# A change to a kernel

A Trainium2 kernel in Tile for eight cores. Each change is traced through the code before it is run; then its result is given, and at the end why.

## The inputs

From the reference program:

~~~python
D_MODEL = 1024
BATCH = 1
SEQ = 2048
DEPTH = 1
D_MIX = D_MODEL
D_POOL = D_MIX // 4
POOL_WINDOWS = (2, 4, 8, 16)
N_POOL_GROUPS = len(POOL_WINDOWS)
POOL_GROUP = D_POOL // N_POOL_GROUPS
D_CONF = 3 * D_MIX // 8
D_SCONV = D_MIX - D_POOL - D_CONF
CONF_KERNEL = 31
SCONV_KERNEL = 3
D_IN = D_POOL + 2 * D_CONF + 3 * D_SCONV
N_MEM = 256
XATTN_HEADS = 4
XATTN_HEAD_DIM = D_MODEL // XATTN_HEADS
D_FF = 2816
FFN_CONV_KERNEL = 3
EPS = 1e-6
kernel_name = "hybrid_pool_conformer_shortconv_trunk"
_drawn_inputs = setup_float32
def setup_float32(seed: int = 0) -> dict:
    key = jax.random.key(0)
    ks = jax.random.split(key, 26)
    f32 = jnp.float32
    def nrm(k, shape, scale):
        return jax.random.normal(k, shape, f32) * scale
    def gain(k, shape):
        return 1.0 + 0.05 * jax.random.normal(k, shape, f32)
    L, D = DEPTH, D_MODEL
    return {
        "x": nrm(ks[0], (BATCH, SEQ, D), 1.0),
        "mem": nrm(ks[1], (BATCH, N_MEM, D), 1.0),
        "mem_norm": gain(ks[2], (D,)),
        "mix_pre_norm": gain(ks[3], (L, D)),
        "mix_post_norm": gain(ks[4], (L, D)),
        "w_in": nrm(ks[5], (L, D, D_IN), D ** -0.5),
        "pool_maps": nrm(ks[6], (L, N_POOL_GROUPS, POOL_GROUP, POOL_GROUP), POOL_GROUP ** -0.5),
        "pool_scale": gain(ks[7], (L, D_POOL)),
        "conf_dw_w": nrm(ks[8], (L, CONF_KERNEL, D_CONF), CONF_KERNEL ** -0.5),
        "conf_dw_b": nrm(ks[9], (L, D_CONF), 0.01),
        "conf_ln_g": gain(ks[10], (L, D_CONF)),
        "conf_ln_b": nrm(ks[11], (L, D_CONF), 0.01),
        "sconv_w": nrm(ks[12], (L, SCONV_KERNEL, D_SCONV), SCONV_KERNEL ** -0.5),
        "w_out": nrm(ks[13], (L, D_MIX, D), D_MIX ** -0.5),
        "xattn_pre_norm": gain(ks[14], (L, D)),
        "xattn_post_norm": gain(ks[15], (L, D)),
        "xattn_wq": nrm(ks[16], (L, D, D), D ** -0.5),
        "xattn_wk": nrm(ks[17], (L, D, D), D ** -0.5),
        "xattn_wv": nrm(ks[18], (L, D, D), D ** -0.5),
        "xattn_wo": nrm(ks[19], (L, D, D), D ** -0.5),
        "ffn_pre_norm": gain(ks[20], (L, D)),
        "ffn_post_norm": gain(ks[21], (L, D)),
        "ffn_w_up": nrm(ks[22], (L, D, 2 * D_FF), D ** -0.5),
        "ffn_conv_w": nrm(ks[23], (L, FFN_CONV_KERNEL, 2 * D_FF), FFN_CONV_KERNEL ** -0.5),
        "ffn_w_down": nrm(ks[24], (L, D_FF, D), D_FF ** -0.5),
    }
def setup_float32(seed=0):
    import zlib
    import numpy as np
    out = dict(_drawn_inputs(seed))
    spreads = {}
    factors = {'conf_dw_b': 8.0, 'conf_ln_g': 2.757, 'conf_ln_b': 23.153, 'pool_scale': 4.475}
    for name, (base, spread) in spreads.items():
        noise = np.random.default_rng([zlib.crc32(name.encode()), seed]).standard_normal(out[name].shape)
        drawn = base * np.exp(spread * noise) if base else spread * noise
        out[name] = __import__('jax').numpy.asarray(drawn.astype(out[name].dtype))
    for name, factor in factors.items():
        out[name] = (out[name] * factor).astype(out[name].dtype)
    return out
def setup_inputs():
    return {k: jnp.asarray(v).astype(jnp.bfloat16) for k, v in setup_float32(0).items()}
~~~

## The kernel

This version passes the check below.

~~~python
import numpy as np
import concourse.bass as bass
import concourse.tile as tile
from concourse import mybir
from concourse.libnrt import (
    PhysicalAddress,
    get_dma_mask_from_physical,
    logical_to_physical_core_id,
)
from concourse.masks import make_identity
BF = mybir.dt.bfloat16
F32 = mybir.dt.float32
ACT = mybir.ActivationFunctionType
ALU = mybir.AluOpType
AX = mybir.AxisListType
ET = mybir.EngineType
EPS = 1e-6
LNEXP = "natural_log_exp_and_others"
SILU = "silu_and_others"
def input_shard_spec():
    return {
        "mem": (None, "hbm", None),
        "xattn_wq": (None, None, ("core_a", "core_b")),
        "xattn_wk": (None, None, ("core_a", "core_b")),
        "xattn_wv": (None, None, ("core_a", "core_b")),
        "xattn_wo": (None, ("core_a", "core_b"), None),
    }
def core_table():
    t = np.zeros((8, 128, 64), np.float32)
    t[:, :, 0] = 1.0
    t[0, :, 0] = 0.0
    for m in range(2):
        for p in range(128):
            w = (2, 4, 8, 16)[m * 2 + p // 64]
            t[:, p, 2 + m] = 1.0 / w
            for j in range(16):
                t[:, p, 8 + m * 16 + j] = 1.0
                t[0, p, 8 + m * 16 + j] = w / min(j + 1, w)
    for c in range(1, 8):
        t[c, :, 48 + c - 1] = 1.0
    return t
def gather_route(arm):
    rank = arm.logical % 8
    first = logical_to_physical_core_id(arm.logical - rank, arm.pa.node_id & 1, trn_type="TRN2")
    to = PhysicalAddress.from_phys(first)
    return rank, to, get_dma_mask_from_physical(arm.pa.phys, first)
def kernel(tc, ins, outs):
    nc = tc.nc
    out = outs[0]
    x_in = ins["x"]
    table = nc.inline_tensor(core_table(), name="core_tab")
    pid = nc.sync.partition_id()
    vscr = nc.dram_tensor("vscr", [385, 288], BF)
    with tc.sbuf_pool(name="const", bufs=1) as cp, \
            tc.sbuf_pool(name="big", bufs=1) as bp, \
            tc.sbuf_pool(name="work", bufs=2) as wp, \
            tc.psum_pool(name="psz", bufs=4) as pz, \
            tc.psum_pool(name="psy", bufs=4) as py, \
            tc.manual_schedule(engines={ET.PE, ET.SP, ET.Activation, ET.DVE, ET.Pool}):
        def T(name, shape, dt=BF, pool=wp, **k):
            return pool.tile(shape, dt, name=name, **k)
        def bank(tag, shape=(128, 512), dt=F32):
            return (pz if tag == "z" else py).tile(list(shape), dt, name="ps" + tag, tag=tag)
        nc.scalar.preload_act_table_set(LNEXP)
        w_in = ins["w_in"][0, :, :].rearrange("(k p) c -> p k c", p=128)
        base = pid * 256
        xs = [cp.tile([128, 1024], BF, name=f"x{i}") for i in range(2)]
        xh = cp.tile([32, 1024], BF, name="xhalo", tag="t2k", bufs=4)
        tab = cp.tile([128, 64], F32, name="tab")
        st0 = cp.tile([8, 128], BF, name="st0")
        st1 = cp.tile([128, 128], BF, name="st1")
        st2 = cp.tile([128, 128], BF, name="st2")
        st3 = cp.tile([44, 128], BF, name="st3")
        cwr = cp.tile([96, 128], BF, name="cwr")
        ident = cp.tile([128, 128], BF, name="ident")
        ones = cp.tile([128, 128], BF, name="ones")
        epst = cp.tile([128, 1], F32, name="epst")
        zrow = cp.tile([1, 288], BF, name="zrow")
        mapsd = cp.tile([128, 2, 128], BF, name="mapsd")
        nc.vector.memset(ones[:], 1.0)
        nc.vector.memset(epst[:], EPS)
        nc.vector.memset(st1[:], 0.0)
        nc.vector.memset(cwr[:], 0.0)
        nc.vector.memset(zrow[:], 0.0)
        nc.vector.memset(st2[:], 0.0)
        nc.vector.memset(mapsd[:], 0.0)
        make_identity(nc, ident[:])
        def rows(dst, r0, src, n, eng=nc.gpsimd):
            eng.dma_start(out=dst[r0:r0 + n, :], in_=src.rearrange("(r c) -> r c", c=128))
        win = {}
        for nm in "gapcxb":
            win[nm] = bp.tile([128, 8, 384], BF, name=f"win_{nm}", tag="wz", bufs=8)
        def load_win(nm, c0, n, k0=0, k1=8, eng=nc.sync):
            eng.dma_start(out=win[nm][:, k0:k1, :n], in_=w_in[:, k0:k1, c0:c0 + n])
        def up_tile(name, shape, tag):
            return bp.tile(shape, BF, name=name, tag=tag, bufs=4)
        load_win("g", 640, 384, 0, 2, nc.scalar)
        rows(st0, 0, ins["mix_pre_norm"][0, :], 8, nc.scalar)
        nc.sync.dma_start(out=xs[1][:], in_=x_in[0, bass.ds(base + 128, 128), :])
        nc.sync.dma_start(out=xs[0][:], in_=x_in[0, bass.ds(base, 128), :])
        nc.sync.dma_start(out=xh[:], in_=x_in[0, bass.ds(((pid + 7) & 7) * 256 + 224, 32), :])
        load_win("g", 640, 384, 2, 8)
        nc.sync.dma_start(out=tab[:], in_=table[bass.ds(pid, 1), :, :].rearrange("a p c -> (a p) c"))
        load_win("a", 256, 384)
        load_win("p", 0, 256)
        load_win("c", 1408, 384)
        load_win("x", 1792, 384)
        memt = cp.tile([128, 1024], BF, name="memt", tag="t2k", bufs=4)
        nc.sync.dma_start(out=memt[:], in_=ins["mem"][0, :, :])
        load_win("b", 1024, 384)
        cw_src = ins["conf_dw_w"][0, :, :]
        for a in range(4):
            nj = 8 if a < 3 else 7
            nc.gpsimd.dma_start(out=cwr[:nj * 12, a * 32:a * 32 + 32],
                                in_=cw_src[a:a + 4 * nj - 3:4, :].rearrange("j (q c) -> j q c", c=32))
        rows(st1, 118, ins["sconv_w"][0, :, :].rearrange("k c -> (k c)"), 9)
        rows(st1, 109, ins["conf_dw_b"][0, :], 3)
        rows(st1, 112, ins["conf_ln_g"][0, :], 3)
        rows(st1, 115, ins["conf_ln_b"][0, :], 3)
        rows(st1, 8, ins["mem_norm"][:], 8)
        msk = cp.tile([128, 32], BF, name="msk")
        nc.gpsimd.tensor_tensor(msk[:], ident[:, 0:32], ident[:, 32:64], ALU.add)
        nc.gpsimd.tensor_tensor(msk[:], msk[:], ident[:, 64:96], ALU.add)
        nc.gpsimd.tensor_tensor(msk[:], msk[:], ident[:, 96:128], ALU.add)
        def to_cols(st, n, nm):
            k = st.shape[0]
            p = bank("y", (128, 128), BF)
            nc.tensor.transpose(p[:, :k], st[:, :], ident[:k, :k])
            o = cp.tile([128, k], F32, name=nm)
            nc.vector.tensor_copy(o[:], p[:, :k])
            return o
        def rsq(ss, n, nm, bias=None):
            r = T("r_" + nm, [128, 1], F32)
            nc.scalar.activation(r[:n, :], ss, ACT.Ln, bias=(epst if bias is None else bias)[:n, :], scale=1.0 / 1024)
            nc.scalar.activation(r[:n, :], r[:n, :], ACT.Exp, scale=-0.5)
            return r
        def sq_act(ap, n, ss, **k):
            junk = T("junkact", [128, 1024], bufs=1)
            nc.scalar.activation(junk[:n, :ap.shape[-1]], ap, ACT.Square, accum_out=ss, **k)
        def stats(src, n, nm):
            ss = T("ss_" + nm, [128, 2], F32)
            sq_act(src[:n, 0:512], n, ss[:n, 0:1])
            junk = T("junkdve", [128, 512], bufs=1)
            nc.vector.scalar_tensor_tensor(junk[:n, :], src[:n, 512:1024], 1.0, src[:n, 512:1024], ALU.mult, ALU.mult, accum_out=ss[:n, 1:2])
            b = T("b_" + nm, [128, 1], F32)
            nc.vector.tensor_scalar(b[:n, :], ss[:n, 1:2], 1.0 / 1024, EPS, ALU.mult, ALU.add)
            return ss[:n, 0:1], n, nm, b
        def diag(n, r, r2=None):
            d = T("rdiag", [128, 128], bufs=4)
            nc.vector.tensor_scalar(d[:n, :n], ident[:n, :n], r, r2, ALU.mult, *([] if r2 is None else [ALU.mult]))
            return d[:n, :n]
        def warm(n):
            p = bank("z")
            for _ in range(n):
                nc.tensor.matmul(p[:, :128], ones[:], ones[:], start=True, stop=True)
        def tmm(srcs, n, k0, k1, tag):
            plain = srcs[0][1] is None
            p = bank(tag, (128, k1 - k0, 128), BF if plain else F32)
            for k in range(k0, k1):
                for j, (src, d) in enumerate(srcs):
                    a = src[:n, k * 128:(k + 1) * 128]
                    if plain:
                        nc.tensor.transpose(p[:, k - k0, :n], a, ident[:n, :n])
                    else:
                        nc.tensor.matmul(p[:, k - k0, :n], a, d, start=(j == 0), stop=(j == len(srcs) - 1))
            return p
        def evac(eng, p, n, dst, k0, k1, g=None, step=2):
            if g is None:
                (nc.scalar.copy if eng == "act" else nc.vector.tensor_copy)(dst[:, k0:k1, :], p[:, :, :n])
            elif eng == "act":
                for k in range(k0, k1):
                    nc.scalar.mul(dst[:, k, :], p[:, k - k0, :n], g[:, k:k + 1])
            else:
                for a in range(k0, k1, step):
                    b = min(a + step, k1)
                    nc.vector.tensor_tensor(dst[:, a:b, :], p[:, a - k0:b - k0, :n], g[:, a:b].unsqueeze(2).to_broadcast([128, b - a, n]), ALU.mult)
        def transp(srcs, n, dst, g=None, tag="z"):
            ks = 3 if srcs[0][1] is None and g is not None else 4
            for eng, k0, k1 in (("act", 0, ks), ("dve", ks, 8)):
                evac(eng, tmm(srcs, n, k0, k1, tag), n, dst, k0, k1, g, 8)
        warm(46)
        sa = stats(xs[1], 128, "ma")
        ra = rsq(*sa)
        gmix = cp.tile([128, 8], F32, name="gmix")
        p = bank("z", (128, 128), BF)
        nc.tensor.transpose(p[:, :8], st0[:, :], ident[:8, :8])
        nc.vector.tensor_copy(gmix[:], p[:, :8])
        hT = cp.tile([128, 8, 288], BF, name="hT", tag="hT")
        da = diag(128, ra[:])
        ssb = T("ss_mb", [128, 1], F32)
        sq_act(xs[0][:], 128, ssb[:])
        rb = rsq(ssb[:], 128, "mb")
        ssh = T("ss_mh", [128, 1], F32)
        sq_act(xh[:32, :], 32, ssh[:32, :])
        h1, h0, hh = hT[:, :, 160:288], hT[:, :, 32:160], hT[:, :, 0:32]
        pt1 = [tmm([(xs[1], da)], 128, k, k + 4, "z") for k in (0, 4)]
        evac("dve", pt1[0], 128, h1, 0, 4, gmix)
        db = diag(128, rb[:])
        evac("dve", pt1[1], 128, h1, 4, 8, gmix)
        rh = rsq(ssh[:32, :], 32, "mh")
        warm(6)
        def proj(nm, m, lo, hi=288, p=None):
            if p is None:
                p = bank("z")
            for k in range(8):
                nc.tensor.matmul(p[:, lo:hi], win[nm][:, k, m * 128:(m + 1) * 128], hT[:, k, lo:hi], start=(k == 0), stop=(k == 7))
            return p
        pg = [bank("z") for _ in range(3)]
        def g_cols(k0, k1):
            for k in range(k0, k1):
                for m in range(3):
                    nc.tensor.matmul(pg[m][:, 160:288], win["g"][:, k, m * 128:(m + 1) * 128], hT[:, k, 160:288], start=(k == 0), stop=(k == 7))
        g_cols(0, 4)
        pt0 = [tmm([(xs[0], db)], 128, k, k + 4, "y") for k in (0, 4)]
        evac("dve", pt0[0], 128, h0, 0, 4, gmix)
        evac("act", pt0[1], 128, h0, 4, 8, gmix)
        g_cols(4, 8)
        dh = diag(32, rh[:32, :], tab[:32, 0:1])
        for m in range(3):
            proj("g", m, 32, 160, pg[m])
        pa = [proj("a", 0, 32)]
        transp([(xh, dh)], 32, hh, gmix, tag="y")
        nc.scalar.preload_act_table_set(SILU)
        pa.append(proj("a", 1, 32, 288, bank("y")))
        th = []
        for m in range(3):
            proj("g", m, 0, 32, pg[m])
            t = T("th", [128, 288], bufs=3)
            nc.scalar.activation(t[:], pg[m][:, :288], ACT.Tanh, scale=0.5)
            th.append(t)
        proj("a", 0, 0, 32, pa[0])
        proj("a", 1, 0, 32, pa[1])
        pa.append(proj("a", 2, 0, 288, bank("y")))
        nc.scalar.preload_act_table_set(LNEXP)
        cwc = to_cols(cwr, 96, "cwc")
        cwh = cp.tile([128, 96], BF, name="cwh")
        nc.vector.tensor_scalar(cwh[:], cwc[:], 0.5, None, ALU.mult)
        W4 = cp.tile([128, 96, 32], BF, name="W4", tag="actb")
        for q in range(4):
            nc.gpsimd.tensor_tensor(W4[:, q * 24:q * 24 + 24, :], msk[:].unsqueeze(1).to_broadcast([128, 24, 32]),
                                    cwh[:, q * 24:q * 24 + 24].unsqueeze(2).to_broadcast([128, 24, 32]), ALU.mult)
        vall = cp.tile([128, 3, 288], BF, name="vall")
        for m in range(3):
            nc.vector.scalar_tensor_tensor(vall[:, m, :], th[m][:], 1.0, pa[m][:, :288], ALU.add, ALU.mult)
        rows(st2, 0, ins["pool_scale"][0, :], 2)
        rows(st2, 2, ins["xattn_pre_norm"][0, :], 8)
        rows(st2, 10, ins["ffn_pre_norm"][0, :], 8)
        rows(st2, 18, ins["ffn_conv_w"][0, 0:2, :].rearrange("k c -> (k c)"), 88)
        rows(st3, 0, ins["ffn_conv_w"][0, 2, :], 44)
        for a in range(2):
            nc.gpsimd.dma_start(out=mapsd[a * 64:a * 64 + 64, :, a * 64:a * 64 + 64],
                                in_=ins["pool_maps"][0, :, :, :].rearrange("(m a) p c -> a p m c", a=2)[a, :, :, :])
        wouts = [up_tile("wout", [128, 2, 1024], "up") for _ in range(4)]
        wk = up_tile("wk", [128, 8, 256], "mb")
        wq = up_tile("wq", [128, 8, 256], "mb")
        wv = up_tile("wv", [128, 8, 256], "mb")
        wo = up_tile("wo", [128, 2, 1024], "mb")
        def load_x(t, nm):
            nc.sync.dma_start(out=t[:], in_=ins[nm][0, :, :].rearrange("(k p) c -> p k c", p=128))
        def load_wout(j):
            nc.sync.dma_start(out=wouts[j][:], in_=ins["w_out"][0, :, :].rearrange("(k p) c -> p k c", p=128)[:, 2 * j:2 * j + 2, :])
        nc.sync.dma_start(out=vscr[384:385, :], in_=zrow[:])
        load_x(wk, "xattn_wk")
        load_x(wq, "xattn_wq")
        load_x(wv, "xattn_wv")
        load_x(wo, "xattn_wo")
        nc.sync.dma_start(out=vscr[0:384, :].rearrange("(m p) t -> p m t", p=128), in_=vall[:])
        load_wout(0)
        V4 = cp.tile([128, 12, 284], BF, name="V4", tag="acta")
        for s in range(4):
            nc.sync.dma_start(out=V4[s * 32:s * 32 + 32, :, :],
                              in_=vscr[:, :].flatten()[s + 2:s + 2 + 384 * 288].rearrange("(g c t) -> c g t", g=12, t=288)[:, :, :284])
        for j in range(1, 4):
            load_wout(j)
        gb = {}
        for nm in ("mix_post_norm", "xattn_post_norm"):
            gb[nm] = cp.tile([128, 1024], BF, name=nm, tag="gb", bufs=2)
            nc.sync.dma_start(out=gb[nm][:], in_=ins[nm][0, :].partition_broadcast(128))
        us, ssum = [], []
        for m in range(2):
            pp = proj("p", m, 16)
            u = T("u", [128, 288], F32)
            nc.scalar.copy(u[:, 16:288], pp[:, 16:288])
            s = T("s", [128, 288], F32)
            nc.gpsimd.tensor_tensor(s[:, 17:288], u[:, 17:288], u[:, 16:287], ALU.add)
            steps = [(2, 64)] if m == 0 else [(2, 0), (4, 0), (8, 64)]
            for sh, lo in steps:
                s2_ = T("s2", [128, 288], F32, bufs=3)
                if lo:
                    nc.gpsimd.tensor_copy(s2_[0:lo, 32:288], s[0:lo, 32:288])
                j0 = 19 if sh == 2 else (23 if sh == 4 else 32)
                nc.gpsimd.tensor_tensor(s2_[lo:, j0:288], s[lo:, j0:288], s[lo:, j0 - sh:288 - sh], ALU.add)
                s = s2_
            nc.gpsimd.tensor_tensor(s[:, 32:48], s[:, 32:48], tab[:, 8 + 16 * m:24 + 16 * m], ALU.mult)
            us.append(u)
            ssum.append(s)
        yT = cp.tile([128, 8, 256], BF, name="yT")
        rmem = rsq(*stats(memt, 128, "mem"))
        dmem = diag(128, rmem[:])
        for m in range(3):
            pc = proj("c", m, 30)
            zc = T("zc", [128, 288])
            nc.scalar.copy(zc[:, 30:288], pc[:, 30:288])
            px = proj("x", m, 30)
            q = T("q", [128, 288])
            nc.vector.tensor_tensor(q[:, 30:288], zc[:, 30:288], px[:, 30:288], ALU.mult)
            if m == 0:
                c1 = to_cols(st1, 128, "c1")
            sc = T("sc", [128, 256])
            nc.vector.tensor_scalar(sc[:], q[:, 30:286], c1[:, 118 + m:119 + m], None, ALU.mult)
            nc.vector.scalar_tensor_tensor(sc[:], q[:, 31:287], c1[:, 121 + m:122 + m], sc[:], ALU.mult, ALU.add)
            nc.vector.scalar_tensor_tensor(sc[:], q[:, 32:288], c1[:, 124 + m:125 + m], sc[:], ALU.mult, ALU.add)
            pb = proj("b", m, 32)
            nc.vector.tensor_tensor(yT[:, 5 + m, :], sc[:], pb[:, 32:288], ALU.mult)
            if m == 1:
                mT = cp.tile([128, 8, 128], BF, name="mT", tag="t2k", bufs=4)
                transp([(memt, dmem)], 128, mT, c1[:, 8:16], tag="y")
        kT = cp.tile([128, 2, 128], BF, name="kT")
        vT = cp.tile([128, 2, 128], BF, name="vT")
        c2 = to_cols(st2, 128, "c2")
        c3 = to_cols(st3, 44, "c3")
        c2q = cp.tile([128, 8], F32, name="c2q")
        nc.vector.tensor_scalar(c2q[:], c2[:, 2:10], 1.0 / 16.0, None, ALU.mult)
        def kv(w, dst, copy=nc.scalar.copy):
            for d in range(2):
                p = bank("z")
                for k in range(8):
                    nc.tensor.matmul(p[:, :128], w[:, k, d * 128:(d + 1) * 128], mT[:, k, :], start=(k == 0), stop=(k == 7))
                copy(dst[:, d, :], p[:, :128])
        kv(wk, kT)
        wqT = cp.tile([128, 2, 1024], BF, name="wqT", tag="wqT")
        for d in range(2):
            for hf in range(2):
                p = bank("y", (128, 4, 128), BF)
                for k in range(4):
                    nc.tensor.transpose(p[:, k, :], wq[:, hf * 4 + k, d * 128:(d + 1) * 128], ident[:])
                if hf:
                    nc.vector.tensor_copy(wqT[:, d, hf * 512:hf * 512 + 512], p[:].rearrange("p a b -> p (a b)"))
                else:
                    nc.scalar.copy(wqT[:, d, hf * 512:hf * 512 + 512], p[:].rearrange("p a b -> p (a b)"))
        pls = []
        for m in range(2):
            pl = T("pl", [128, 256])
            nc.vector.scalar_tensor_tensor(pl[:], ssum[m][:, 32:288], tab[:, 2 + m:3 + m], us[m][:, 32:288], ALU.mult, ALU.subtract)
            pls.append(pl)
        vc = cp.tile([128, 3, 256], BF, name="vc")
        def conv(m):
            p = bank("z")
            for j in range(8):
                for g in range(4):
                    nc.tensor.matmul(p[g * 32:g * 32 + 32, :256], W4[:, j * 12 + m * 4 + g, :], V4[:, m * 4 + g, 4 * j:4 * j + 256],
                                     start=(j == 0), stop=(j == 7), tile_position=(0, g * 32))
            nc.scalar.activation(vc[:, m, :], p[:, :256], ACT.Identity, bias=c1[:, 109 + m:110 + m])
        amine = cp.tile([128, 8, 128], BF, name="amine", tag="t2k", bufs=4)
        bmine = cp.tile([128, 1024], BF, name="bmine", tag="t2k", bufs=4)
        aall = bp.tile([128, 8, 8, 128], BF, name="aall", tag="ab", bufs=2)
        ball = bp.tile([128, 8, 1024], BF, name="ball", tag="ab", bufs=2)
        def ytiles():
            return [bank("y") for _ in range(2)]
        x1, x1T, rr, yps, ssx = {}, {}, {}, {}, {}
        W_FIRST, W_LAST = (5, 6, 7, 0, 1), (2, 3, 4)
        def w_out(ti, ks, hfs=(0, 1), first=False, last=False):
            if ti not in yps:
                yps[ti] = ytiles()
            for j, k in enumerate(ks):
                for hf in hfs:
                    nc.tensor.matmul(yps[ti][hf][:], yT[:, k, ti * 128:ti * 128 + 128],
                                     wouts[k // 2][:, k % 2, hf * 512:hf * 512 + 512],
                                     start=(first and j == 0), stop=(last and j == len(ks) - 1))
        def post(yps, g, xt, nm, **k):
            ss = T("pss_" + nm, [128, 2], F32)
            b = T("pb_" + nm, [128, 1], F32)
            yg = T("yg", [128, 1024], tag="w2k", bufs=3)
            o = cp.tile([128, 1024], BF, name="o_" + nm, **k)
            for hf in range(2):
                sl = slice(hf * 512, hf * 512 + 512)
                sq_act(yps[hf][:], 128, ss[:, hf:hf + 1])
                if hf == 0:
                    nc.vector.tensor_scalar(b[:], ss[:, 0:1], 1.0 / 1024, EPS, ALU.mult, ALU.add)
                else:
                    r = rsq(ss[:, 1:2], 128, "p" + nm, b)
                nc.vector.tensor_tensor(yg[:, sl], yps[hf][:], g[:, sl], ALU.mult)
            nc.scalar.mul(yg[:, 512:1024], yg[:, 512:1024], r[:])
            nc.vector.scalar_tensor_tensor(o[:, 0:512], yg[:, 0:512], r[:], xt[:, 0:512], ALU.mult, ALU.add)
            nc.vector.tensor_tensor(o[:, 512:1024], yg[:, 512:1024], xt[:, 512:1024], ALU.add)
            return o
        order = (1, 0)
        def mix_post(ti):
            x1[ti] = post(yps[ti], gb["mix_post_norm"], xs[ti], f"a{ti}")
        def x1_T(ti):
            x1T[ti] = cp.tile([128, 8, 128], BF, name=f"x1T{ti}", tag="t2k", bufs=4)
            transp([(x1[ti], None)], 128, x1T[ti])
        def x1_rms(ti):
            ss = T(f"ss_x{ti}", [128, 1], F32)
            sq_act(x1[ti][:], 128, ss[:])
            ssx[ti] = ss
            rr[ti] = rsq(ss[:], 128, f"x{ti}")
        with tc.collective(replica_groups=[list(range(8))], shared_outs=[aall[:], ball[:]], sems=2) as cc:
            s1, s2 = cc.sems
            for m in range(3):
                conv(m)
            for mm in range(2):
                p = bank("z")
                nc.tensor.matmul(p[:, :256], mapsd[:, mm, :], pls[mm][:], start=True, stop=True)
                nc.scalar.mul(yT[:, mm, :], p[:, :256], c2[:, mm:mm + 1])
            for k4 in range(0, 8, 4):
                p = bank("z", (128, 4, 128))
                for k in range(k4, k4 + 4):
                    for d in range(2):
                        nc.tensor.matmul(p[:, k - k4, :], wqT[:, d, k * 128:(k + 1) * 128], kT[:, d, :], start=(d == 0), stop=(d == 1))
                nc.vector.tensor_tensor(amine[:, k4:k4 + 4, :], p[:], c2q[:, k4:k4 + 4].unsqueeze(2).to_broadcast([128, 4, 128]), ALU.mult)
            cc.remote_dma_broadcast_einops(aall[:], amine[:], remote_sem=s1, repeat="R p k m -> S p R k m")
            kv(wv, vT, nc.vector.tensor_copy)
            pm = bank("z")
            for m in range(3):
                nc.tensor.matmul(pm[:, :256], ones[:], vc[:, m, :], start=(m == 0), stop=(m == 2))
            sq = cp.tile([128, 3, 256], BF, name="sq")
            for m in range(3):
                nc.vector.scalar_tensor_tensor(vc[:, m, :], pm[:, :256], -1.0 / 384.0, vc[:, m, :], ALU.mult, ALU.add)
                nc.scalar.activation(sq[:, m, :], vc[:, m, :], ACT.Square)
            w_out(1, W_FIRST, (0,), first=True)
            pv = bank("z")
            for m in range(3):
                nc.tensor.matmul(pv[:, :256], ones[:], sq[:, m, :], start=(m == 0), stop=(m == 2))
            rl = T("rl", [128, 256], F32, bufs=1)
            nc.scalar.activation(rl[:], pv[:, :256], ACT.Ln, bias=epst[:], scale=1.0 / 384)
            rlb = T("rlb", [128, 256])
            nc.scalar.activation(rlb[:], rl[:], ACT.Exp, scale=-0.5)
            nc.scalar.preload_act_table_set(SILU)
            w_out(1, W_FIRST, (1,), first=True)
            for hf in range(2):
                p = bank("z")
                for d in range(2):
                    nc.tensor.matmul(p[:], vT[:, d, :], wo[:, d, hf * 512:(hf + 1) * 512], start=(d == 0), stop=(d == 1))
                if hf == 0:
                    for m in range(3):
                        t = T("lnt", [128, 256], bufs=3)
                        nc.vector.tensor_tensor(t[:], vc[:, m, :], rlb[:], ALU.mult)
                        nc.scalar.activation(yT[:, 2 + m, :], t[:], ACT.Silu, bias=c1[:, 115 + m:116 + m], scale=c1[:, 112 + m:113 + m])
                    nc.scalar.preload_act_table_set(LNEXP)
                nc.vector.tensor_copy(bmine[:, hf * 512:(hf + 1) * 512], p[:])
            cc.remote_dma_broadcast_einops(ball[:], bmine[:], remote_sem=s2, repeat="R p f -> S p R f")
            w_out(0, W_FIRST, (0,), first=True)
            w_out(1, W_LAST, last=True)
            mix_post(1)
            w_out(0, W_FIRST, (1,), first=True)
            w_out(0, W_LAST, (0,), last=True)
            w_out(0, W_LAST[:1], (1,))
            x1_T(1)
            w_out(0, W_LAST[1:], (1,), last=True)
            mix_post(0)
            x1_rms(1)
            cc.wait_inc(s1, 16, acquire=[aall[:]])
            cc.wait_inc(s2, 16, acquire=[ball[:]])
        sps, P = {}, {}
        def scores(ti, lo, hi):
            if lo == 0:
                sps[ti] = ytiles()
            for j in range(lo, hi):
                hf, k = j // 8, j % 8
                nc.tensor.matmul(sps[ti][hf][:], x1T[ti][:, k, :], aall[:, hf * 4:hf * 4 + 4, k, :], start=(k == 0), stop=(k == 7))
        def softmax(ti):
            P[ti] = T("P", [128, 1024], tag="w2k", bufs=3)
            nb, se, rs = [[T(nm, [128, 2], F32, bufs=4) for _ in range(2)] for nm in ("nb", "se", "rs")]
            for hf in range(2):
                nc.vector.tensor_reduce(nb[hf][:], sps[ti][hf][:].rearrange("p (a b) -> p a b", a=2), AX.X, ALU.max)
                nc.vector.tensor_scalar(nb[hf][:], nb[hf][:], rr[ti][:], -1.0, ALU.mult, ALU.mult)
                for a in range(2):
                    h = hf * 2 + a
                    nc.scalar.activation(P[ti][:, h * 256:h * 256 + 256], sps[ti][hf][:, a * 256:a * 256 + 256], ACT.Exp,
                                         bias=nb[hf][:, a:a + 1], scale=rr[ti][:], accum_out=se[hf][:, a:a + 1])
            yield
            for hf in range(2):
                nc.vector.reciprocal(rs[hf][:], se[hf][:])
                for a in range(2):
                    h = hf * 2 + a
                    nc.vector.tensor_scalar(P[ti][:, h * 256:h * 256 + 256], P[ti][:, h * 256:h * 256 + 256], rs[hf][:, a:a + 1], None, ALU.mult)
                yield
        PT = {}
        def pt(ti, hf):
            if hf == 0:
                PT[ti] = cp.tile([128, 8, 128], BF, name=f"PT{ti}", tag="t2k", bufs=4)
            k = hf * 4
            evac(("act", "dve")[hf], tmm([(P[ti], None)], 128, k, k + 4, "z"), 128, PT[ti], k, k + 4)
        def attn_out(ti, hf, lo, hi):
            if hf == 0 and lo == 0:
                yps[ti] = ytiles()
            for R in range(lo, hi):
                nc.tensor.matmul(yps[ti][hf][:], PT[ti][:, R, :], ball[:, R, hf * 512:hf * 512 + 512], start=(R == 0), stop=(R == 7))
        h2 = cp.tile([128, 8, 258], BF, name="h2", tag="hT")
        x2 = {}
        def post_pre(ti):
            x2[ti] = cp.tile([128, 1024], BF, name=f"x2_{ti}")
            return (gb["xattn_post_norm"], yps[ti], T(f"ssb{ti}", [128, 6], F32), T(f"bb{ti}", [128, 4], F32),
                    T("yg", [128, 1024], tag="w2k", bufs=3))
        def post_T(ti, tag, d):
            dst, g = h2[:, :, 2 + ti * 128:130 + ti * 128], c2[:, 10:18]
            ps = [tmm([(x2[ti], d)], 128, k, k + 4, tag) for k in (0, 4)]
            yield
            evac("act", ps[0], 128, dst, 0, 4, g)
            yield
            evac("dve", ps[1], 128, dst, 4, 8, g)
            yield
        def attn_post1():
            ti = 1
            g, y, ss, b, yg = post_pre(ti)
            sq_act(y[0][:], 128, ss[:, 0:1])
            nc.vector.tensor_tensor(yg[:, 0:512], y[0][:], g[:, 0:512], ALU.mult)
            yield
            nc.vector.tensor_scalar(b[:, 0:1], ss[:, 0:1], 1.0 / 1024, EPS, ALU.mult, ALU.add)
            sq_act(y[1][:], 128, ss[:, 1:2])
            r = rsq(ss[:, 1:2], 128, f"b{ti}", b[:, 0:1])
            nc.vector.tensor_tensor(yg[:, 512:1024], y[1][:], g[:, 512:1024], ALU.mult)
            yield
            nc.scalar.mul(yg[:, 512:1024], yg[:, 512:1024], r[:])
            nc.vector.scalar_tensor_tensor(x2[ti][:, 0:512], yg[:, 0:512], r[:], x1[ti][:, 0:512], ALU.mult, ALU.add)
            nc.vector.tensor_tensor(x2[ti][:, 512:1024], yg[:, 512:1024], x1[ti][:, 512:1024], ALU.add)
            sq_act(x2[ti][:, 0:512], 128, ss[:, 2:3])
            junk = T("junkdve", [128, 512], bufs=1)
            nc.vector.scalar_tensor_tensor(junk[:], x2[ti][:, 512:1024], 1.0, x2[ti][:, 512:1024], ALU.mult, ALU.mult, accum_out=ss[:, 3:4])
            nc.vector.tensor_scalar(b[:, 1:2], ss[:, 3:4], 1.0 / 1024, EPS, ALU.mult, ALU.add)
            yield
            r = rsq(ss[:, 2:3], 128, f"f{ti}", b[:, 1:2])
            d = diag(128, r[:])
            yield from post_T(ti, "z", d)
        def attn_post0():
            ti = 0
            g, y, ss, b, yg = post_pre(ti)
            junk = T("junkdve", [128, 512], bufs=1)
            lo, hi = slice(0, 512), slice(512, 1024)
            sq_act(y[0][:], 128, ss[:, 0:1])
            yield
            nc.vector.tensor_tensor(yg[:, lo], y[0][:], g[:, lo], ALU.mult)
            nc.vector.tensor_scalar(b[:, 0:1], ss[:, 0:1], 1.0 / 1024, EPS, ALU.mult, ALU.add)
            nc.vector.tensor_scalar(b[:, 1:2], ssx[ti][:], 1.0 / 1024, EPS, ALU.mult, ALU.add)
            yield
            sq_act(yg[:, lo], 128, ss[:, 1:2], scale=1.0 / 32)
            yield
            nc.vector.scalar_tensor_tensor(junk[:], yg[:, lo], 2.0 / 1024, x1[ti][:, lo], ALU.mult, ALU.mult, accum_out=ss[:, 2:3])
            yield
            sq_act(y[1][:], 128, ss[:, 3:4])
            nc.vector.tensor_tensor(yg[:, hi], y[1][:], g[:, hi], ALU.mult)
            r = rsq(ss[:, 3:4], 128, f"b{ti}", b[:, 0:1])
            sq_act(yg[:, hi], 128, ss[:, 4:5], scale=1.0 / 32)
            nc.vector.scalar_tensor_tensor(junk[:], yg[:, hi], 2.0 / 1024, x1[ti][:, hi], ALU.mult, ALU.mult, accum_out=ss[:, 5:6])
            nc.vector.scalar_tensor_tensor(x2[ti][:, lo], yg[:, lo], r[:], x1[ti][:, lo], ALU.mult, ALU.add)
            nc.vector.tensor_scalar(b[:, 2:3], ss[:, 4:5], ss[:, 1:2], r[:], ALU.add, ALU.mult)
            nc.vector.tensor_scalar(b[:, 2:3], b[:, 2:3], ss[:, 2:3], ss[:, 5:6], ALU.add, ALU.add)
            r2 = T("r_f0", [128, 1], F32)
            nc.scalar.activation(r2[:], b[:, 2:3], ACT.Ln, bias=b[:, 1:2], scale=r[:])
            nc.scalar.activation(r2[:], r2[:], ACT.Exp, scale=-0.5)
            nc.vector.scalar_tensor_tensor(x2[ti][:, hi], yg[:, hi], r[:], x1[ti][:, hi], ALU.mult, ALU.add)
            yield
            d = diag(128, r2[:])
            yield from post_T(ti, "y", d)
        scores(1, 0, 14)
        x1_T(0)
        scores(1, 14, 16)
        for _ in softmax(1):
            pass
        scores(0, 0, 14)
        pt(1, 0)
        pt(1, 1)
        scores(0, 14, 16)
        x1_rms(0)
        attn_out(1, 0, 0, 8)
        sm = softmax(0)
        next(sm)
        next(sm)
        attn_out(1, 1, 0, 6)
        pt(0, 0)
        st1 = attn_post1()
        next(st1)
        next(sm)
        attn_out(1, 1, 6, 8)
        attn_out(0, 0, 0, 2)
        next(st1)
        pt(0, 1)
        attn_out(0, 0, 2, 8)
        next(st1)
        st0 = attn_post0()
        next(st0)
        attn_out(0, 1, 0, 6)
        next(st1)
        next(st0)
        w_up = ins["ffn_w_up"][0, :, :].rearrange("(k p) c -> p k c", p=128)
        w_dn = ins["ffn_w_down"][0, :, :].rearrange("(k p) c -> p k c", p=128)
        acts = [cp.tile([128, 11, 256], BF, name="act" + t, tag="act" + t) for t in "ab"]
        wt = {}
        def load_up(c):
            for hv in range(2):
                t = up_tile("wup", [128, 8, 256], ("up", "mb")[hv])
                nc.sync.dma_start(out=t[:], in_=w_up[:, :, hv * 2816 + c * 256:hv * 2816 + c * 256 + 256])
                wt[c, hv] = t
        def cw(tap, i):
            return c3[:, i:i + 1] if tap == 2 else c2[:, 18 + tap * 44 + i:19 + tap * 44 + i]
        up_ps = {}
        def up(ihs, lo, hi, tags="", k0=0, k1=8):
            for (i, hv), tag in zip(ihs, tags):
                if (i, hv) not in up_ps:
                    up_ps[i, hv] = bank(tag)
            for k in range(k0, k1):
                for i, hv in ihs:
                    nc.tensor.matmul(up_ps[i, hv][:, lo:hi], wt[i // 2, hv][:, k, i % 2 * 128:i % 2 * 128 + 128], h2[:, k, lo:hi], start=(k == 0), stop=(k == 7))
        cvs = {}
        pend = []
        def conv_end():
            p, t2, ii, i = pend.pop()
            nc.vector.scalar_tensor_tensor(t2[:], p[:, 0:256], cw(0, ii), t2[:], ALU.mult, ALU.add)
            cvs.setdefault(i, []).append(t2)
        def up_conv(i):
            for hv in range(2):
                p = up_ps.pop((i, hv))
                ii = hv * 22 + i
                t2 = T(f"cv{hv}", [128, 256], bufs=3)
                nc.scalar.mul(t2[:], p[:, 2:258], cw(2, ii))
                nc.vector.scalar_tensor_tensor(t2[:], p[:, 1:257], cw(1, ii), t2[:], ALU.mult, ALU.add)
                if pend:
                    conv_end()
                pend.append((p, t2, ii, i))
                if i < 4:
                    conv_end()
        def up_act(i):
            sg = T("sg", [128, 256])
            nc.scalar.activation(sg[:], cvs[i][0][:], ACT.Silu)
            nc.gpsimd.tensor_tensor(acts[i // 11][:, i % 11, :], sg[:], cvs[i][1][:], ALU.mult)
        NF = 3
        for c in range(4):
            load_up(c)
        dn = []
        def load_dn(c):
            t = bp.tile([128, 3, 1024], BF, name="wdn", tag="wz", bufs=8)
            n = min(3, 22 - c * 3)
            nc.sync.dma_start(out=t[:, :n, :], in_=w_dn[:, c * 3:c * 3 + n, :])
            dn.append(t)
        for c in range(3):
            load_dn(c)
        next(st1)
        next(st0)
        next(st1)
        attn_out(0, 1, 6, 8)
        next(st0)
        next(st0)
        hal = cp.tile([128, 16], BF, name="hal")
        hall = cp.tile([128, 8, 16], BF, name="hall")
        nc.gpsimd.tensor_copy(hal[:].rearrange("p (k j) -> p k j", j=2), h2[:, :, 256:258])
        with tc.collective(replica_groups=[list(range(8))], shared_outs=[hall[:]], sems=1) as cc:
            (s1,) = cc.sems
            cc.remote_dma_broadcast_einops(hall[:], hal[:], remote_sem=s1, repeat="R p f -> S p R f")
            cc.wait_inc(s1, 16, acquire=[hall[:]])
        fill = [(i, hv) for i in range(NF) for hv in range(2)]
        up(fill[:4], 130, 258, "zzyy")
        up(fill[4:], 130, 258, "zz")
        for _ in range(4):
            next(st0, 0)
        pid_pool = nc.gpsimd.partition_id()
        hm = T("hm", [128, 8, 16])
        nc.gpsimd.tensor_tensor(hm[:], hall[:], tab[:, 48:56].unsqueeze(2).to_broadcast([128, 8, 16]), ALU.mult)
        for n in (4, 2, 1):
            nc.gpsimd.tensor_tensor(hm[:, 0:n, :], hm[:, 0:n, :], hm[:, n:2 * n, :], ALU.add)
        hs = hm[:, 0, :]
        nc.gpsimd.tensor_copy(h2[:, :, 0:2], hs.rearrange("p (k j) -> p k j", j=2))
        pieces = [(1, 0, 2), (1, 64, 2), (0, 0, 4), (0, 32, 4), (0, 64, 4), (0, 96, 4)]
        gbf = cp.tile([128, 1024], BF, name="ffn_post_norm", tag="gb", bufs=2)
        gview = ins["ffn_post_norm"][0, :]
        gain = {2: gbf[:, 0:512], 4: gbf[:, 512:768]}
        res = [cp.tile([128, 1024], BF, name=f"res{j}", tag="t2k", bufs=4) for j in range(2)]
        slot = [(0, 0), (0, 512), (1, 0), (1, 256), (1, 512), (1, 768)]
        for i in range(22):
            if i % 2 == 0 and i // 2 + 4 < 11:
                load_up(i // 2 + 4)
            if i % 2 == 0 and i < 10:
                load_dn(3 + i // 2)
            if i == 0:
                up(fill[:4], 0, 130, k1=4)
                up(fill[:2], 0, 130, k0=4)
                up(fill[2:4], 0, 130, k0=4)
                up(fill[4:], 0, 130)
            if i >= NF:
                up([(i, 0)], 0, 258, "z")
                up([(i, 1)], 0, 258, "y")
            up_conv(i)
            if i == 0:
                nc.scalar.preload_act_table_set(SILU)
            if i:
                up_act(i - 1)
        conv_end()
        up_act(21)
        for n in (2, 4):
            for q in range(n):
                nc.sync.dma_start(out=gain[n][q * 128 // n:(q + 1) * 128 // n, :],
                                  in_=gview[q * 1024 // n:(q + 1) * 1024 // n].partition_broadcast(128 // n))
        for (ti, t0, n), (j, c0) in zip(pieces, slot):
            w, W = 128 // n, 1024 // n
            for q in range(n):
                nc.sync.dma_start(out=res[j][q * w:(q + 1) * w, c0:c0 + W], in_=x2[ti][t0:t0 + w, q * W:(q + 1) * W])
        evs = [bp.tile([128, 8192], BF, name=f"ev{j}", tag="ab", bufs=2) for j in range(2)]
        ev = [evs[j][:, c0 * 8:(c0 + 1024 // n) * 8].rearrange("p (r f) -> p r f", r=8) for (ti, t0, n), (j, c0) in zip(pieces, slot)]
        pairs, pairsf = {}, cp.tile([128, 128], F32, name="pairsf")
        for n in (2, 4):
            w = 128 // n
            pairs[n] = cp.tile([128, 128], BF, name=f"pairs{n}")
            for q in range(n):
                if n == 2:
                    nc.gpsimd.tensor_tensor(pairs[n][:, q * w:(q + 1) * w], ident[:, 0:64], ident[:, 64:128], ALU.add)
                else:
                    nc.gpsimd.tensor_copy(pairs[n][:, q * w:(q + 1) * w], msk[:])
        nc.gpsimd.tensor_copy(pairsf[:], pairs[4][:])
        nc.scalar.preload_act_table_set(LNEXP)
        NP = len(pieces)
        dps = [None] * NP
        def down(i, k0, k1):
            ti, t0, n = pieces[i]
            w, W = 128 // n, 1024 // n
            if k0 == 0:
                dps[i] = bank("y")
            for k in range(k0, k1):
                for q in range(n):
                    nc.tensor.matmul(dps[i][q * w:(q + 1) * w, :W], acts[k // 11][:, k % 11, ti * 128 + t0:ti * 128 + t0 + w],
                                     dn[k // 3][:, k % 3, q * W:(q + 1) * W], start=(k == 0), stop=(k == 21), tile_position=(0, q * w))
        def combine(dst, lhsT, rhs, c, n):
            w = 128 // n
            for q in range(n):
                nc.tensor.matmul(dst[q * w:(q + 1) * w, 0:c], lhsT[:, q * w:(q + 1) * w], rhs[:], start=True, stop=True, tile_position=(0, q * w))
        with tc.collective(replica_groups=[list(range(8))], shared_outs=[e[:, 1:8, :] for e in ev], sems=NP, alternate_barrier_sems=True) as cc:
            down(0, 0, 22)
            for i, ((ti, t0, n), (j, c0)) in enumerate(zip(pieces, slot)):
                W, p = 1024 // n, dps[i]
                ss = T("pss", [128, 1], F32)
                sq_act(p[:, :W], 128, ss[:])
                pt_ = bank("z")
                if i < NP - 1:
                    hl = T("hl", [128, 2])
                    nc.vector.tensor_copy(hl[:, 0:1], ss[:])
                    nc.vector.tensor_tensor(hl[:, 1:2], ss[:], hl[:, 0:1], ALU.subtract)
                    down(i + 1, 0, 8)
                    combine(pt_, pairs[n], hl, 2, n)
                else:
                    combine(pt_, pairsf, ss, 1, n)
                yg = T("yg", [128, 1024], tag="w2k", bufs=3)
                nc.vector.tensor_tensor(yg[:, :W], p[:, :W], gain[n], ALU.mult)
                b = None
                if i < NP - 1:
                    b = T("pcb", [128, 1], F32)
                    nc.vector.tensor_scalar(b[:], pt_[:, 1:2], 1.0 / 1024, EPS, ALU.mult, ALU.add)
                r = rsq(pt_[:, 0:1], 128, "pc", b)
                nc.vector.scalar_tensor_tensor(ev[i][:, 0, :], yg[:, :W], r[:], res[j][:, c0:c0 + W], ALU.mult, ALU.add)
                if i < NP - 1:
                    down(i + 1, 8, 22)
            for arm in tc.SwitchCoreId([ET.Pool], n=256):
                rank, to, mask = gather_route(arm)
                if rank:
                    for i in range(NP):
                        cc.remote_dma(ev[i][:, rank, :], ev[i][:, 0, :], remote_sem=cc.sems[i], local_sem=None, pid=to.pnc, routing_id=to.rid, dma_engine_mask=mask)
                else:
                    cc.wait_entry_barrier(synchronizes=[])
                    first = arm.logical
                    inc = sum(bin(get_dma_mask_from_physical(
                        logical_to_physical_core_id(first + r, arm.pa.node_id & 1, trn_type="TRN2"), arm.pa.phys)).count("1") for r in range(1, 8))
                    for i in range(NP):
                        cc.wait_inc(cc.sems[i], inc, acquire=[ev[i][:, 1:8, :]])
        oview = out[0, :, :]
        for i, (ti, t0, n) in enumerate(pieces):
            w, W = 128 // n, 1024 // n
            t = ti * 128 + t0
            for q in range(n):
                eng, me = (nc.gpsimd, pid_pool) if i == NP - 1 and q % 2 else (nc.sync, pid)
                eng.dma_start(out=oview.rearrange("(r t) f -> t r f", t=256)[t:t + w, :, q * W:(q + 1) * W],
                              in_=ev[i][q * w:(q + 1) * w, :, :], cond=(me == 0))
~~~

## The check

Each version is built for the chip and then run in the instruction-level simulator with its race detector on. The run must end, and the outputs must be finite and agree with the reference within bounds. A version can fail by a data race, a semaphore race, a deadlock, NaN or inf, wrong values, a read of memory that it has not written, or a refusal by the build. The simulator fills memory that was never written with NaN and refuses most reads of bytes that still belong to an earlier tile. Tile gives a tile its slot at its first write; tiles of one tag take their slots in the order in which the code first writes them, while other ready work may be reordered; a deadlock over slots is found when the kernel is built.

## Change 1, to the kernel above

~~~diff
--- before.py
+++ after.py
@@ -504,8 +504,9 @@
         def attn_post1():
             ti = 1
             g, y, ss, b, yg = post_pre(ti)
+            nc.vector.tensor_tensor(yg[:, 0:512], y[0][:], g[:, 0:512], ALU.mult)
+            yield
             sq_act(y[0][:], 128, ss[:, 0:1])
-            nc.vector.tensor_tensor(yg[:, 0:512], y[0][:], g[:, 0:512], ALU.mult)
             yield
             nc.vector.tensor_scalar(b[:, 0:1], ss[:, 0:1], 1.0 / 1024, EPS, ALU.mult, ALU.add)
             sq_act(y[1][:], 128, ss[:, 1:2])
@@ -522,7 +523,7 @@
             yield
             r = rsq(ss[:, 2:3], 128, f"f{ti}", b[:, 1:2])
             d = diag(128, r[:])
-            yield from post_T(ti, "z", d)
+            yield from post_T(ti, "y", d)
         def attn_post0():
             ti = 0
             g, y, ss, b, yg = post_pre(ti)
@@ -543,13 +544,14 @@
             r = rsq(ss[:, 3:4], 128, f"b{ti}", b[:, 0:1])
             sq_act(yg[:, hi], 128, ss[:, 4:5], scale=1.0 / 32)
             nc.vector.scalar_tensor_tensor(junk[:], yg[:, hi], 2.0 / 1024, x1[ti][:, hi], ALU.mult, ALU.mult, accum_out=ss[:, 5:6])
-            nc.vector.scalar_tensor_tensor(x2[ti][:, lo], yg[:, lo], r[:], x1[ti][:, lo], ALU.mult, ALU.add)
+            nc.scalar.mul(yg[:, lo], yg[:, lo], r[:])
             nc.vector.tensor_scalar(b[:, 2:3], ss[:, 4:5], ss[:, 1:2], r[:], ALU.add, ALU.mult)
             nc.vector.tensor_scalar(b[:, 2:3], b[:, 2:3], ss[:, 2:3], ss[:, 5:6], ALU.add, ALU.add)
             r2 = T("r_f0", [128, 1], F32)
             nc.scalar.activation(r2[:], b[:, 2:3], ACT.Ln, bias=b[:, 1:2], scale=r[:])
             nc.scalar.activation(r2[:], r2[:], ACT.Exp, scale=-0.5)
             nc.vector.scalar_tensor_tensor(x2[ti][:, hi], yg[:, hi], r[:], x1[ti][:, hi], ALU.mult, ALU.add)
+            nc.vector.tensor_tensor(x2[ti][:, lo], yg[:, lo], x1[ti][:, lo], ALU.add)
             yield
             d = diag(128, r2[:])
             yield from post_T(ti, "y", d)
@@ -566,21 +568,22 @@
         attn_out(1, 0, 0, 8)
         sm = softmax(0)
         next(sm)
+        st1 = attn_post1()
+        next(st1)
         next(sm)
         attn_out(1, 1, 0, 6)
         pt(0, 0)
-        st1 = attn_post1()
         next(st1)
         next(sm)
         attn_out(1, 1, 6, 8)
-        attn_out(0, 0, 0, 2)
+        attn_out(0, 0, 0, 1)
+        pt(0, 1)
         next(st1)
-        pt(0, 1)
-        attn_out(0, 0, 2, 8)
+        attn_out(0, 0, 1, 8)
         next(st1)
         st0 = attn_post0()
         next(st0)
-        attn_out(0, 1, 0, 6)
+        attn_out(0, 1, 0, 8)
         next(st1)
         next(st0)
         w_up = ins["ffn_w_up"][0, :, :].rearrange("(k p) c -> p k c", p=128)
@@ -602,29 +605,43 @@
             for k in range(k0, k1):
                 for i, hv in ihs:
                     nc.tensor.matmul(up_ps[i, hv][:, lo:hi], wt[i // 2, hv][:, k, i % 2 * 128:i % 2 * 128 + 128], h2[:, k, lo:hi], start=(k == 0), stop=(k == 7))
-        cvs = {}
+        cvs, parts = {}, {}
+        def conv_start(p, o, n, t2, ii):
+            nc.scalar.mul(t2, p[:, o + 2:o + 2 + n], cw(2, ii))
+            nc.vector.scalar_tensor_tensor(t2, p[:, o + 1:o + 1 + n], cw(1, ii), t2, ALU.mult, ALU.add)
+            return p, o, n, t2, ii
+        def conv_end(p, o, n, t2, ii):
+            nc.vector.scalar_tensor_tensor(t2, p[:, o:o + n], cw(0, ii), t2, ALU.mult, ALU.add)
+        def cv_tile(i, hv):
+            cvs.setdefault(i, []).append(T(f"cv{hv}", [128, 256], bufs=5))
+            return cvs[i][hv]
+        def up_packed(i, hv, p, o, lo, hi):
+            for k in range(8):
+                nc.tensor.matmul(p[:, o:o + hi - lo], wt[i // 2, hv][:, k, i % 2 * 128:i % 2 * 128 + 128], h2[:, k, lo:hi], start=(k == 0), stop=(k == 7))
         pend = []
-        def conv_end():
-            p, t2, ii, i = pend.pop()
-            nc.vector.scalar_tensor_tensor(t2[:], p[:, 0:256], cw(0, ii), t2[:], ALU.mult, ALU.add)
-            cvs.setdefault(i, []).append(t2)
+        def conv_flush():
+            while pend:
+                conv_end(*pend.pop())
         def up_conv(i):
             for hv in range(2):
-                p = up_ps.pop((i, hv))
-                ii = hv * 22 + i
-                t2 = T(f"cv{hv}", [128, 256], bufs=3)
-                nc.scalar.mul(t2[:], p[:, 2:258], cw(2, ii))
-                nc.vector.scalar_tensor_tensor(t2[:], p[:, 1:257], cw(1, ii), t2[:], ALU.mult, ALU.add)
-                if pend:
-                    conv_end()
-                pend.append((p, t2, ii, i))
-                if i < 4:
-                    conv_end()
+                if i in packed:
+                    c = conv_start(up_ps.pop((i, hv)), hv * 132, 130, cvs[i][hv][:, 0:130], hv * 22 + i)
+                else:
+                    c = conv_start(up_ps.pop((i, hv)), 0, 256, cv_tile(i, hv)[:], hv * 22 + i)
+                conv_flush()
+                pend.append(c)
+        def packed_conv(i):
+            for hv in range(2):
+                p, o = packed[i][hv]
+                c = conv_start(p, o, 126, cv_tile(i, hv)[:, 130:256], hv * 22 + i)
+                conv_flush()
+                pend.append(c)
         def up_act(i):
             sg = T("sg", [128, 256])
             nc.scalar.activation(sg[:], cvs[i][0][:], ACT.Silu)
             nc.gpsimd.tensor_tensor(acts[i // 11][:, i % 11, :], sg[:], cvs[i][1][:], ALU.mult)
-        NF = 3
+        NF, PACKS = 2, ((2, 3), (4,))
+        packed = {}
         for c in range(4):
             load_up(c)
         dn = []
@@ -638,7 +655,6 @@
         next(st1)
         next(st0)
         next(st1)
-        attn_out(0, 1, 6, 8)
         next(st0)
         next(st0)
         hal = cp.tile([128, 16], BF, name="hal")
@@ -649,10 +665,23 @@
             cc.remote_dma_broadcast_einops(hall[:], hal[:], remote_sem=s1, repeat="R p f -> S p R f")
             cc.wait_inc(s1, 16, acquire=[hall[:]])
         fill = [(i, hv) for i in range(NF) for hv in range(2)]
-        up(fill[:4], 130, 258, "zzyy")
-        up(fill[4:], 130, 258, "zz")
-        for _ in range(4):
-            next(st0, 0)
+        up(fill, 130, 258, "zzzz")
+        next(st0)
+        tail = []
+        for pk in PACKS:
+            p = bank("y")
+            for j, i in enumerate(pk):
+                packed[i] = [(p, (j * 2 + hv) * 128) for hv in range(2)]
+                tail += [(i, hv, *packed[i][hv], 130, 258) for hv in range(2)]
+        for a in tail[:-1]:
+            up_packed(*a)
+        next(st0)
+        up_packed(*tail[-1])
+        next(st0)
+        next(st0, 0)
+        for i in packed:
+            packed_conv(i)
+        conv_flush()
         pid_pool = nc.gpsimd.partition_id()
         hm = T("hm", [128, 8, 16])
         nc.gpsimd.tensor_tensor(hm[:], hall[:], tab[:, 48:56].unsqueeze(2).to_broadcast([128, 8, 16]), ALU.mult)
@@ -672,11 +701,14 @@
             if i % 2 == 0 and i < 10:
                 load_dn(3 + i // 2)
             if i == 0:
-                up(fill[:4], 0, 130, k1=4)
+                up(fill, 0, 130, k1=4)
                 up(fill[:2], 0, 130, k0=4)
-                up(fill[2:4], 0, 130, k0=4)
-                up(fill[4:], 0, 130)
-            if i >= NF:
+                up(fill[2:], 0, 130, k0=4)
+            if i in packed:
+                up_ps[i, 0] = up_ps[i, 1] = bank("z")
+                for hv in range(2):
+                    up_packed(i, hv, up_ps[i, hv], hv * 132, 0, 132)
+            elif i >= NF:
                 up([(i, 0)], 0, 258, "z")
                 up([(i, 1)], 0, 258, "y")
             up_conv(i)
@@ -684,7 +716,7 @@
                 nc.scalar.preload_act_table_set(SILU)
             if i:
                 up_act(i - 1)
-        conv_end()
+        conv_flush()
         up_act(21)
         for n in (2, 4):
             for q in range(n):
~~~

### Trace

1. The diff, in order:
 - `attn_post1`: the `yg` product and the square of `y[0]` are split by a new `yield`; its `post_T` moves from tag "z" to "y".
 - `attn_post0`: the low half of `x2` becomes a ScalarE `mul` in place on `yg`, then a VectorE add.
 - Driver: `attn_post1` starts earlier, `pt(0, 1)` moves up, and `attn_out(0, 1, 0, 8)` is whole.
 - FFN: new `conv_start`, `cv_tile`, `up_packed`, `conv_flush`, `packed_conv`, and a rewritten `conv_end`; `cv0`/`cv1` go from 3 to 5 bufs.
 - Fill: NF 3→2, `fill` takes "zzzz", and `PACKS` puts blocks 2, 3, 4 in two "y" banks.
 - Loop: packed blocks compute columns 0:132 in one "z" bank.

2. Generator counts. `attn_post1` now yields after: product (1), square (2), rsq (3), x2 (4), transposes (5), ACT evacuation (6), DVE evacuation (7). Calls: one before the second `next(sm)`, one after `pt(0, 0)`, one after `pt(0, 1)`, one after `attn_out(0, 0, 1, 8)`, one after `attn_out(0, 1, 0, 8)`, two later: seven. `attn_post0` has eight yields: two calls early, three before `hal`, then three plus `next(st0, 0)`. Both run to their end.

3. Does an early read meet an unwritten bank? Call 1 of st1 reads `y[0]`, which `attn_out(1, 0, 0, 8)` has finished. `y[1]` is read at call 3, after `attn_out(1, 1, 6, 8)`. `attn_out(0, 0, 0, 1)` needs only `PT[0][:, 0]`, from `pt(0, 0)`; R=1..7 come after `pt(0, 1)`, and that follows the `next(sm)` that normalises heads 2 and 3. st0 reads `y[1]` only in its fifth call, after `attn_out(0, 1, 0, 8)`. Each reader follows its writer.

4. New operands in `attn_post0`. `nc.scalar.mul(yg[:, lo], yg[:, lo], r[:])` comes after the ScalarE square and the VectorE `junk` product that want the unscaled `yg`. `x2[ti][:, lo]` is written by the later add, before the diagonal transposes. Two bf16 SBUF inputs both start at partition 0. The arithmetic is unchanged apart from one bf16 rounding.

5. "y" slots, four banks: `sps[1]` 0,1; `sps[0]` 2,3; `yps[1]` 0,1; `yps[0]` 2,3; `post_T(1)` 0,1; after them come `post_T(0)`, the packs, then `up([(5, 1)], ..., "y")`. `post_T(1)` needs `yps[1]` drained, done at call 3. The packs need `post_T(1)` evacuated, done at calls 6 and 7. `post_T(0)` needs `yps[0]` read, done in st0's call 5. No bank waits on a later reader.

6. "z" slots: the fill takes all four after the `pt` tiles have been evacuated. Does anything ask for a fifth before a release? `post_T(1)` has left "z". Block 2's bank takes the slot of (0,0), whose `conv_end` runs at the second half of `up_conv(0)`. Block 3 takes (0,1), block 4 (1,0), block 5 (1,1), flushed at i=2. No cycle.

7. Accumulation in packed banks. Bank one holds (2,0), (2,1), (3,0), (3,1) at columns 0, 128, 256, 384; each `up_packed` runs k=0..7 entirely before the next. The Trainium skill's PSUM page says `first_mm` clears the bank's bits but keeps the data, so a finished neighbour survives. 384+128=512 fits the bank; the loop uses 2×132=264. Readers are issued after the whole bank is written, and Tile orders same-bank accesses by two engines.

8. Convolution indices. Output t needs h2 columns t, t+1, t+2. Loop half: n=130 reads o..o+131 with o=0 or 132, exactly the 132 columns. Tail half: outputs 130..255 need columns 130..257; n=126 reads o..o+127. The pieces meet at 130. Block 21 ends with `conv_flush()`, then `up_act(21)`. `h2[:, :, 130:258]` comes from `post_T(1)`; columns 0:2 come from the Pool copy before the loop. Each value has its writer.

9. `cv` lifetimes at 5 bufs: first writes in order 2, 3, 4, 0, 1, 5. Block 5 reuses block 0's slot, freed by `up_act(0)` at i=1; block 6 reuses 1's, freed at i=2; block 7 reuses 2's, freed at i=3. `up_act(i-1)` follows the flush of its second half.

10. Space: two tags times two more slots of 512 B is 2048 B per partition. Does it fit? All three SBUF pools are open together. Sizes in bytes, with tiles padded to 32:
 - `const`: x 4096, t2k 8192, tab/st0–3/cwr/ident/ones 2048, epst 32, zrow 576, mapsd 512, msk 64, gmix 32, hT 4608, cwc 384, cwh 192, actb 6144, vall 1728, acta 6816, gb 4096, yT 4096, c1/c2/c3/c2q 1248, kT/vT 1024, wqT 4096, vc/sq 3072, o 4096, x2 4096, hal/hall 288, pairs 1024. Sum 62560.
 - `big`: wz 49152, up 16384, mb 16384, ab 32768. Sum 114688.
 - `work`, large: junkact 2048, junkdve 1024, rdiag 1024, th 1728, u 2304, s 2304, s2 3456, zc 1152, q 1152, sc 1024, pl 1024, w2k 6144, rl 1024, rlb 1024, lnt 1536, cv 3072, sg 1024, hm 512. Sum 32576.
 - `work`, small: thirteen `r_` tags 832, six `ss_` 384, `b_` 128, `pss` 192, `pb_` 128, pcb 64, ssb/bb 256, nb/se/rs 384, hl 64. Sum 2432.
 Before: 212256.

11. The limit. The Trainium skill's SBUF page gives 224 KiB active less 16 KiB of descriptor scratch, 212992 B. The passing version leaves 736 B, which agrees with its passing. With 2048 B more the total is 214304, over by 1312. No SBUF tag is dropped by the change: NF and PACKS add or drop none, and `post_T` keeps its SBUF buffers.

12. How firm is that? Unpadded, the small tags shrink to 512 B and `const` by 44 B, giving 212340, which would fit by 652. Padding to 32 B per partition is the allocator's stated rule, so the padded count governs.

13. Weighing: the ordering, bank and index checks all close. The one finding is the `bufs=5` growth, met at allocation before anything runs and on every schedule. The forecast is a refusal for lack of SBUF, with doubt left by the narrow margin.

Verdict before the run: the build refuses it (chance of passing: 37 in 100).

### Result

The version was refused by the build.

~~~text
ValueError: Not enough space for pool "work" with 36.1875 kb per partition, max_allocated=0 in MemoryType.SB. There was 34.75 kb per partition left
Pool allocated at kernel.py:67
~~~

## Trying a fix

Step 10 found it: `bufs=5` adds 2048 B. "work" needs 36.1875 kb against 34.75 left, 1.4375 kb short. Block 1 needs all five bufs before `up_act(0)`, so space must come elsewhere: `wqT` is dead when `x2_1` is first written, and sharing frees 2 kb.

~~~diff
--- before.py
+++ after.py
@@ -491,5 +491,5 @@
         x2 = {}
         def post_pre(ti):
-            x2[ti] = cp.tile([128, 1024], BF, name=f"x2_{ti}")
+            x2[ti] = cp.tile([128, 1024], BF, name=f"x2_{ti}", tag=("x2_0", "wqT")[ti])
             return (gb["xattn_post_norm"], yps[ti], T(f"ssb{ti}", [128, 6], F32), T(f"bb{ti}", [128, 4], F32),
                     T("yg", [128, 1024], tag="w2k", bufs=3))
~~~

"const" shrinks by 2048 B, so 36.75 kb is left for the 36.1875 kb of "work", with 0.5625 kb spare. The slot of `wqT` holds 4096 B; its last readers are the `amine` matmuls, issued long before `x2[1]` is written, so no wait cycle arises. The remaining risk is a second fault in the packed banks or the reordered generators, none of which ran before; their order and indices close on paper. Chance of passing: 87 in 100.

The patched version passed the check.

The run confirms that the space freed in "const" is enough and that the reordered generators and packed banks pass; nothing was run on a chip. The patch cures the fault for the check and gives up no part of the change: all five bufs stay. `x2_1` now waits for the `amine` matmuls, which the `aall` exchange already puts before it. `vall`, dead after its store to `vscr`, is another slot that could be shared.

## Why change 1 failed

The deciding rule is the pool's slot arithmetic: a tag costs `bufs` times its largest padded tile, used or not at one moment, and all open pools share one partition. The passing kernel's `T(f"cv{hv}", [128, 256], bufs=3)` kept "work" at 35008 B, which fitted with 576 B to spare. Nothing else protected it.

On a chip. The build refuses this version, so no program exists and nothing reaches a chip.

The trace in hindsight. The forecast was right. Step 10 decided it: its "work" sums, 32576 + 2432 + 2048, give the message's need exactly.

Step 11 is off in two figures. "leaves 736 B" should be 576, and "over by 1312" should be 1472. The message's space left is 35584 B, while the trace's 212992 − 62560 − 114688 gives 35744. The printed tiles of "const" and "big" recount to those sums, so the missing 160 B is not explained by the printed code. Step 12's "would fit by 652" rests on the same 212992; less those 160 B it would be 492.

Step 2 says "Both run to their end". `attn_post1` stops at its seventh yield, with no instruction left after it.

The result settles step 12's doubt: padding counts. The refusal left steps 3 to 9 untested; the patched version keeps the lines they trace, apart from the tag of `x2`, and passes.

To carry over. When a change raises `bufs` on a tag in a nearly full SBUF, add up the whole pool with every small tile padded to 32 B, and compare it with what the other open pools leave.
